# A change to a kernel

A Trainium2 kernel in Tile for eight cores. Each change is traced through the code before it is run; then its result is given, and at the end why.

## The inputs

From the reference program:

~~~python
D_MODEL = 1024
BATCH = 1
SEQ = 1024
DEPTH = 2
N_AB_LAYERS = (DEPTH + 1) // 2
N_C_LAYERS = DEPTH // 2
RG_WIDTH = D_MODEL
RG_BLOCKS = 8
RG_BLOCK_DIM = RG_WIDTH // RG_BLOCKS
RG_CONV = 4
RG_C = 8.0
HG_WIDTH = D_MODEL
HG_HEAD_DIM = 128
HG_HEADS = HG_WIDTH // HG_HEAD_DIM
HG_CHUNK = 64
AB_IN_WIDTH = 2 * RG_WIDTH + 4 * HG_WIDTH
AB_MIX_WIDTH = RG_WIDTH + HG_WIDTH
AB_SPLITS = [RG_WIDTH, 2 * RG_WIDTH, 2 * RG_WIDTH + HG_WIDTH,
             2 * RG_WIDTH + 2 * HG_WIDTH, 2 * RG_WIDTH + 3 * HG_WIDTH]
RW_WIDTH = 2 * D_MODEL
RW_HEAD_DIM = 64
RW_HEADS = RW_WIDTH // RW_HEAD_DIM
RW_LORA = 64
RMS_EPS = 1e-6
GN_EPS = 64e-5
kernel_name = "hybrid_rglru_hgrn2_rwkv7_trunk"
_first_inputs = setup_float32
_narrow_inputs = setup_float32
~~~

The reference program's inputs, by name, type and shape, before any split over the cores:

~~~text
x: bfloat16 [1, 1024, 1024]
ab_norm_g: bfloat16 [1, 1024]
ab_w_in: bfloat16 [1, 1024, 6144]
rg_conv_w: bfloat16 [1, 4, 1024]
rg_conv_b: bfloat16 [1, 1024]
rg_w_a: bfloat16 [1, 8, 128, 128]
rg_b_a: bfloat16 [1, 1024]
rg_w_x: bfloat16 [1, 8, 128, 128]
rg_b_x: bfloat16 [1, 1024]
rg_lambda: bfloat16 [1, 1024]
hg_lb_logits: bfloat16 [2, 1024]
hg_norm_g: bfloat16 [1, 128]
ab_w_out: bfloat16 [1, 2048, 1024]
c_norm_g: bfloat16 [1, 1024]
c_mu: bfloat16 [1, 6, 1024]
c_w_r: bfloat16 [1, 1024, 2048]
c_w_k: bfloat16 [1, 1024, 2048]
c_w_v: bfloat16 [1, 1024, 2048]
c_w_g: bfloat16 [1, 1024, 2048]
c_w0: bfloat16 [1, 2048]
c_w1: bfloat16 [1, 1024, 64]
c_w2: bfloat16 [1, 64, 2048]
c_a0: bfloat16 [1, 2048]
c_a1: bfloat16 [1, 1024, 64]
c_a2: bfloat16 [1, 64, 2048]
c_k_k: bfloat16 [1, 2048]
c_k_a: bfloat16 [1, 2048]
c_r_k: bfloat16 [1, 32, 64]
c_lnx_g: bfloat16 [1, 2048]
c_lnx_b: bfloat16 [1, 2048]
c_w_o: bfloat16 [1, 2048, 1024]
final_g: bfloat16 [1024]
~~~

## The kernel

This version passes the check below. Parts that the changes do not touch are left out, as marked.

~~~python
import math
from contextlib import ExitStack
from concourse import bass, mybir
from concourse import masks as cmasks
from concourse.libnrt import (
    TRN2_NUM_CORES_PER_NODE,
    PhysicalAddress,
    get_dma_mask_from_physical,
    logical_to_physical_core_id,
)
BF = mybir.dt.bfloat16
F32 = mybir.dt.float32
AF = mybir.ActivationFunctionType
OP = mybir.AluOpType
G8 = [list(range(8))]
AX = ("core_a", "core_b", "hbm")
W = 130
NEG = -math.exp(-0.5)
SLOTS = [1, 2, 4, 3, 5, 6, 7]
def input_shard_spec():
    return {
        "rg_conv_w": (None, None, AX),
# ... lines 23 to 43 left out
PA = [
# ... lines 45 to 52 left out
PB = [
# ... lines 54 to 84 left out
def flat_rows(ap, n):
    nd = len(ap.shape)
    f = ap[tuple(slice(None) for _ in range(nd))].flatten()
    return f.rearrange("(r f) -> r f", r=n)
def kernel(tc, ins, outs):
    nc = tc.nc
    V, S, P, T = nc.vector, nc.scalar, nc.gpsimd, nc.tensor
    pid = nc.partition_id()
    E = mybir.EngineType
    CORE3 = {E.Activation, E.DVE, E.PE, E.Pool}
    def mm(out, lhsT, rhs, start=True, stop=True):
        T.matmul(out, lhsT, rhs, start=start, stop=stop, skip_group_check=True)
    def act(out, in_, func, bias=None, scale=1.0, accum_out=None):
        kw = {}
        if bias is not None:
            kw["bias"] = bias
        if accum_out is not None:
            kw["accum_out"] = accum_out
        S.activation(out, in_, func, scale=scale, **kw)
    def ln_exp():
        S.preload_act_table_set("natural_log_exp_and_others")
    def exp_tanh():
        S.preload_act_table_set("exp_and_others")
    def warm(ps, src, n):
        for _ in range(n):
            mm(ps, ident[:], src)
    def flat(x):
        return x.rearrange("p a b -> p (a b)")
    def blk(x):
        return x.rearrange("p (c t) -> p c t", c=8)
    def blk4(x):
        return x.rearrange("p (c t) -> p c t", c=4)
    def a2a(out, in_, pattern, after=None):
        with tc.collective(replica_groups=G8, shared_outs=[out], sems=1) as cc:
            (recv,) = cc.sems
            inc = cc.remote_dma_broadcast_einops(out, in_, remote_sem=recv, **pattern)
            if after is not None:
                after()
            cc.wait_inc(recv, inc, acquire=[out])
    AG = dict(repeat="R p a f -> S p a R f")
    H = [slice(0, 512), slice(512, 1024)]
    HB = [slice(0, 4), slice(4, 8)]
    st_all = ExitStack()
    with st_all:
# ... lines 129 to 135 left out
        ident = cp.tile([128, 128], BF, name="ident")
        prowA = cp.tile([128, 128], BF, name="prowA")
        prowB = cp.tile([128, 128], BF, name="prowB")
        eps = cp.tile([128, 6], F32, name="eps")
        wrk = [wp.tile([128, 8, 256], BF, name=f"wrk{i}") for i in range(3)]
        wrk.append(wg_.tile([128, 8, 256], BF, name="wrk3"))
        lora1 = wp.tile([128, 8, 128], BF, name="lora1")
        lora2 = wp.tile([128, 256], BF, name="lora2")
        wab = wp.tile([128, 2, 128], BF, name="wab")
        wout = wop.tile([128, 16, 1024], BF, name="wout")
        xown = hp.tile([128, 1024], BF, name="xown")
        xh = hp.tile([8, 1024], BF, name="xh")
        esel = hp.tile([8, W], BF, name="esel")
        ish = hp.tile([128, W], BF, name="ish")
        yg = hp.tile([128, 2, 8, W], BF, name="yg")
        DM = hp.tile([128, 32, 128], BF, name="DM")
        DI = {2: 0, 1: 8, 4: 16, 0: 24}
        hT = rp.tile([128, 8, W], BF, name="hT")
        lT = rp.tile([128, 8, 128], BF, name="lT")
        xig = rp.tile([128, 8, 128], BF, name="xig")
        GG = [rp.tile([128, 8], F32, name=f"GG{p}") for p in range(2)]
        hc = rp.tile([128, 16], F32, name="hc")
        m2 = cp.tile([128, 256], BF, name="m2")
        mL = cp.tile([128, 128], BF, name="mL")
        ones = cp.tile([128, 128], BF, name="ones")
        obd = cp.tile([128, 128], BF, name="obd")
        obdh = cp.tile([128, 128], BF, name="obdh")
        cbd = cp.tile([128, 128], BF, name="cbd")
        bdm = cp.tile([128, 2, 128], BF, name="bdm")
        esrc = cp.tile([8, 9], BF, name="esrc")
        PC = {}
# ... lines 167 to 171 left out
        pcols = [cp.tile([128, npar[s_]], F32, name=f"pcol{s_}") for s_ in range(2)]
        def col(name, i=0, n=1):
            s_, o = PC[name]
            return pcols[s_][:, o + i : o + i + n]
        def diag(out, cols, n):
            P.affine_select(
                out=out,
                in_=cols.unsqueeze(2).broadcast_to([128, n, 128]),
                compare_op=OP.is_equal,
                fill=0.0,
                base=0,
                pattern=[[0, n], [-1, 128]],
                channel_multiplier=1,
            )
        lwstk, hpstk = ExitStack(), ExitStack()
        hph = hpstk.enter_context(tc.psum_pool(name="hph", bufs=1))
        with lwstk:
            lw = lwstk.enter_context(tc.sbuf_pool(name="l1w", bufs=1))
            win = [lw.tile([128, 8, 128], BF, name=f"win{j}") for j in range(6)]
            xnT = lw.tile([128, 8, 8, 128], BF, name="xnT")
            def ldw(j):
                nc.sync.dma_start(
                    out=win[j][:],
                    in_=ins["ab_w_in"][0, :, bass.ds(pid * 128 + j * 1024, 128)].rearrange("(k p) f -> p k f", p=128),
                )
# ... lines 197 to 200 left out
            ):
                gbc = xp.tile([128, 1024], BF, name="gbc")
                xn = xp.tile([128, 1024], BF, name="xn")
                xo = xp.tile([128, 8, 128], BF, name="xo")
# ... lines 205 to 229 left out
                ss = xp.tile([128, 1], F32, name="ss")
                rs = xp.tile([128, 1], F32, name="rs")
                junk = xp.tile([128, 1024], BF, name="junk")
# ... lines 233 to 235 left out
                tps = [xps.tile([128, 4, 128], BF, name="xps") for _ in range(2)]
# ... lines 237 to 242 left out
                wps = xps.tile([128, 512], F32, name="wps")
# ... lines 244 to 246 left out
                def later():
                    P.memset(win[1][0:1, 0, 0:1], 0.0)
# ... lines 249 to 273 left out
            hps = [hph.tile([128, 3, W], F32, name=f"hps{i}") for i in range(3)]
            def hview(d):
                return hps[d // 3][:, d % 3, :]
            def hmix(c):
                for d in range(8):
                    for R_ in range(8):
                        mm(hview(d), wout[:, c * 8 + R_, d * 128 : d * 128 + 128], yg[:, c, R_, :], start=False, stop=(R_ == 7 and c == 1))
# ... lines 281 to 284 left out
            ):
                def pt(shape=None, dt=F32):
                    return pp.tile(shape or [128, 512], dt, name="pp")
# ... lines 288 to 290 left out
                dg = lp.tile([128, 4, 128], BF, name="dg")
                diag(dg[:], col("rg_conv_w", 0, 4), 4)
                sc = lp.tile([128, 16], F32, name="sc")
# ... lines 294 to 310 left out
                def proj(j, n):
                    ps = pt()
                    for k in range(8):
                        mm(ps[:], win[j][:, k, :], flat(xnT[:, k])[:, H[n]], start=(k == 0), stop=(k == 7))
                    return ps
# ... lines 316 to 319 left out
                thf = lp.tile([128, 1024], F32, name="thf")
# ... lines 321 to 323 left out
                lf = lp.tile([128, 1024], F32, name="lf")
                ln_exp()
                act(lf[:], thf[:], AF.Ln, scale=sc[:, 8:9], bias=sc[:, 10:11])
                xa = lp.tile([128, 1028], BF, name="xa")
                P.memset(xa[:, 0:4], 0.0)
                ys = lp.tile([128, 2, 8, W], BF, name="ys")
                P.memset(ys[:, :, :, 0:2], 0.0)
                st = lp.tile([128, 8, 128], BF, name="st")
                P.memset(st[:, 0, :], 0.0)
                kf = lp.tile([128, 1024], F32, name="kf")
                cum = lp.tile([128, 1024], F32, name="cum")
# ... lines 335 to 347 left out
                sga = lp.tile([128, 1024], BF, name="sga")
                sgb = lp.tile([128, 1024], BF, name="sgb")
                def silu(dst, n, ps):
                    sg = lp.tile([128, 512], F32, name="sg", tag="sgrr", bufs=2)
                    act(sg[:], ps[:], AF.Tanh, scale=0.5)
                    V.scalar_tensor_tensor(dst[:, H[n]], sg[:], 1.0, ps[:], OP.add, OP.mult)
                xc = lp.tile([128, 1024], BF, name="xc")
# ... lines 355 to 359 left out
                cumn = lp.tile([128, 8, 128], F32, name="cumn")
                cb = blk(cum[:])
                V.tensor_tensor(cumn[:], cb, cb[:, :, 63:64].broadcast_to([128, 8, 128]), OP.subtract)
                gg = lp.tile([128, 8], F32, name="gg")
# ... lines 364 to 366 left out
                thr = lp.tile([128, 1024], F32, name="thr")
                thi = lp.tile([128, 1024], BF, name="thi")
# ... lines 369 to 375 left out
                ep = lp.tile([128, 8, 128], F32, name="ep")
                en = lp.tile([128, 8, 128], F32, name="en")
                tl = lp.tile([128, 1024], F32, name="tl")
                a = lp.tile([128, 1024], F32, name="a", tag="cum")
                asq = lp.tile([128, 1024], F32, name="asq", tag="lf")
                gx = lp.tile([128, 1024], F32, name="gx", tag="thf")
# ... lines 382 to 386 left out
                ki = lp.tile([128, 8, 128], BF, name="ki")
                ke = lp.tile([128, 7, 128], BF, name="ke")
# ... lines 389 to 391 left out
                qd = lp.tile([128, 8, 128], BF, name="qd")
# ... lines 393 to 400 left out
                vn = lp.tile([128, 8, 128], BF, name="vn")
# ... lines 402 to 408 left out
                ken = lp.tile([128, 7, 128], BF, name="ken")
# ... lines 410 to 414 left out
                sT = lp.tile([128, 8, 128], BF, name="sT")
# ... lines 416 to 422 left out
                hsf = lp.tile([128, 1024], F32, name="hsf", tag="lf")
# ... lines 424 to 451 left out
                for c4 in range(2):
                    o2 = lp.tile([128, 512], BF, name="o2", bufs=2)
# ... lines 454 to 456 left out
                    rr = lp.tile([128, 512], F32, name="rr", bufs=2)
# ... lines 458 to 461 left out
                for c4 in range(2):
                    t_ = lp.tile([128, 512], F32, name="t", tag="sgrr", bufs=2)
# ... lines 464 to 472 left out
                V.tensor_copy(ys[:, 1, 1:8, 1:2], ys[:, 1, 0:7, W - 1 : W])
                a2a(yg[:, 1], ys[:, 1], dict(rearrange="R p S f -> S p R f"))
                hmix(0)
        h2stk = ExitStack()
        hq = h2stk.enter_context(tc.sbuf_pool(name="hq", bufs=1, side="right"))
        lo = hq.tile([128, 128], BF, name="lo")
        xi = {i: hq.tile([128, 8, 128], BF, name=f"xi{i}") for i in (3, 0, 2, 1, 4)}
        xi[5] = xig
        vstk, tstk = ExitStack(), ExitStack()
        XV = {}
        with tc.psum_pool(name="ph", bufs=1) as ph, tc.manual_schedule(engines=CORE3):
            V.scalar_tensor_tensor(cbd[:], obd[:], -1.0 / 64, ident[:], OP.mult, OP.add)
            for p in range(2):
                V.tensor_scalar(hc[:, p : p + 1], col("c_w0", p), 0.5, None, OP.mult)
                V.tensor_scalar(hc[:, 2 + p : 3 + p], col("c_a0", p), 0.5, None, OP.mult)
                V.tensor_scalar(hc[:, 4 + p : 5 + p], col("c_k_a", p), 0.5, None, OP.mult)
                V.tensor_scalar(hc[:, 6 + p : 7 + p], col("c_k_a", p), -0.5, 1.0, OP.mult, OP.add)
                V.tensor_scalar(hc[:, 8 + p : 9 + p], col("c_lnx_g", p), 0.5, None, OP.mult)
                V.tensor_scalar(hc[:, 10 + p : 11 + p], col("c_lnx_b", p), 0.5, None, OP.mult)
            sps = ph.tile([128, 256], F32, name="sps")
            h2 = hq.tile([128, 8, W], BF, name="h2")
            hmix(1)
            for i in range(3):
                nd = 3 if i < 2 else 2
                act(h2[:, 3 * i : 3 * i + nd, :], hps[i][:, 0:nd], AF.Square)
            for d in range(8):
                mm(sps[:, 0:W], ones[:], h2[:, d, :], start=(d == 0), stop=(d == 7))
            wps2 = ph.tile([128, 4, 128], F32, name="lerp", bufs=3)
            warm(flat(wps2[:]), wout[:, 0, 0:512], 10)
            rsb = hq.tile([128, W], F32, name="rsb")
            act(rsb[:], sps[:, 0:W], AF.Ln, scale=1.0 / 1024, bias=eps[:, 0:1])
            act(rsb[:], rsb[:], AF.Exp, scale=-0.5)
            exp_tanh()
            u = hq.tile([128, 8, W], BF, name="u")
            dl = hq.tile([128, 8, 128], BF, name="dl")
            for n in range(2):
                for d in range(4 * n, 4 * n + 4):
                    V.scalar_tensor_tensor(u[:, d, :], hview(d), col("c_norm_g", d), rsb[:], OP.mult, OP.mult)
                V.tensor_tensor(dl[:, HB[n]], u[:, HB[n], 1:129], u[:, HB[n], 2:130], OP.subtract)
            def lerp(i, ns=(0, 1)):
                for n in ns:
                    ps = ph.tile([128, 4, 128], F32, name="lerp", bufs=3)
                    for d4 in range(4):
                        d = 4 * n + d4
                        mm(ps[:, d4, :], ident[:], u[:, d, 2:130], start=(d4 == 0), stop=False)
                        mm(ps[:, d4, :], DM[:, DI[i] + d, :], dl[:, d, :], start=False, stop=True)
                    (S.copy if n == 0 else V.tensor_copy)(xi[i][:, HB[n]], ps[:])
            def lerpv(i):
                for d in range(8):
                    V.scalar_tensor_tensor(xi[i][:, d, :], dl[:, d, :], col("c_mu", i * 8 + d), u[:, d, 2:130], OP.mult, OP.add)
            ostk.close()
            vp = vstk.enter_context(tc.sbuf_pool(name="l2v", bufs=1))
            tp = vstk.enter_context(tc.sbuf_pool(name="et", bufs=1))
            vpb = tstk.enter_context(tc.sbuf_pool(name="l2vb", bufs=1))
            tpb = tstk.enter_context(tc.sbuf_pool(name="etb", bufs=1))
            XV[2] = vpb.tile([128, 8, 8, 128], BF, name="xv2")
            XV[0] = vpb.tile([128, 8, 8, 128], BF, name="xv0")
            XV[3] = vp.tile([128, 8, 8, 128], BF, name="xv3")
            with tc.collective(replica_groups=G8, shared_outs=[XV[2][:], lT[:], XV[0][:], XV[3][:]], sems=5) as cc:
                incs = {}
                def send(i, out, in_, pattern):
                    incs[i] = cc.remote_dma_broadcast_einops(out, in_, remote_sem=cc.sems[i], **pattern)
                def recv(i, out):
                    cc.wait_inc(cc.sems[i], incs[i], acquire=[out])
                for n in range(2):
                    lerp(2, (n,))
                    send(n, XV[2][:, HB[n]], xi[2][:, HB[n]], AG)
                lerp(1)
                lerp(4)
                for d in range(8):
                    mm(sps[:, 0:128], lora1[:, d, :], xi[1][:, d, :], start=(d == 0), stop=(d == 7))
                act(lo[0:64, :], sps[0:64, 0:128], AF.Tanh)
                for d in range(8):
                    mm(sps[:, 128:256], lora1[:, d, :], xi[4][:, d, :], start=(d == 0), stop=(d == 7))
                S.copy(lo[64:128, :], sps[64:128, 128:256])
                recv(0, XV[2][:, HB[0]])
                send(2, lT[:], lo[:], dict(repeat="R p f -> S p R f"))
                lerp(0)
                send(3, XV[0][:], xi[0][:], AG)
                for i in range(3):
                    nd = 3 if i < 2 else 2
                    (S.copy if i % 2 == 0 else V.tensor_copy)(hT[:, 3 * i : 3 * i + nd, :], hps[i][:, 0:nd])
                lerpv(3)
                recv(1, XV[2][:, HB[1]])
                send(4, XV[3][:], xi[3][:], AG)
                recv(2, lT[:])
                lerpv(5)
                recv(3, XV[0][:])
                recv(4, XV[3][:])
        hpstk.close()
        h2stk.close()
        hstk.close()
        vgp = st_all.enter_context(tc.sbuf_pool(name="vg", bufs=1, side="right"))
        XV[5] = vgp.tile([128, 8, 8, 128], BF, name="xv5")
        a2a(XV[5][:], xi[5][:], AG)
        el = st_all.enter_context(tc.sbuf_pool(name="el", bufs=1, side="right", reuse_waits="tile"))
        gate = el.tile([128, 2, 1024], BF, name="gate")
        rk = el.tile([128, 2, 1024], BF, name="rk")
        AR = [el.tile([128, 8, 2, 128], BF, name=f"AR{p}") for p in range(2)]
        NB = [el.tile([128, 8, 128], BF, name=f"NB{p}") for p in range(2)]
        KI = [el.tile([128, 8, 128], BF, name=f"KI{p}") for p in range(2)]
        bonv = rk
        VP = el.tile([128, 8, 2, 3, 64], BF, name="VP")
        V.memset(VP[:, :, :, 1, :], 0.0)
        pstk = ExitStack()
        pp = pstk.enter_context(tc.psum_pool(name="pp2", bufs=8))
        pstk.enter_context(tc.manual_schedule(engines=CORE3))
        def proj2(ps, wi, p, xv, n):
            for k in range(8):
                mm(ps[:], wrk[wi][:, k, p * 128 : p * 128 + 128], flat(xv[:, k])[:, H[n]], start=(k == 0), stop=(k == 7))
        def pt2():
            return pp.tile([128, 512], F32, name="pp2")
        kr = [tp.tile([128, 1024], BF, name=f"kr{p}") for p in range(2)]
        ri = [tp.tile([128, 1024], BF, name=f"ri{p}") for p in range(2)]
        kk0 = [tp.tile([128, 1024], BF, name=f"kk0{p}") for p in range(2)]
        tha = [tp.tile([128, 1024], BF, name=f"tha{p}") for p in range(2)]
        Wp = [tp.tile([128, 8, 129], BF, name=f"Wp{p}") for p in range(2)]
        Wn = [tp.tile([128, 8, 128], BF, name=f"Wn{p}") for p in range(2)]
        sss = {}
        order = [(n, p) for n in range(2) for p in range(2)]
        pend = None
        def ssq(item):
            (n_, p_), ksq_ = item
            ps2 = pt2()
            mm(ps2[:], obd[:], ksq_[:])
            sss[(n_, p_)] = ps2
        def kmm(n, p, ks):
            if ks[0] == 0:
                kps[(n, p)] = pt2()
            ps = kps[(n, p)]
            for k in ks:
                mm(ps[:], wrk[0][:, k, p * 128 : p * 128 + 128], flat(XV[2][:, k])[:, H[n]], start=(k == 0), stop=(k == 7))
        def kev(n, p):
            hn = H[n]
            V.tensor_copy(kr[p][:, hn], kps[(n, p)][:])
            V.tensor_scalar(kk0[p][:, hn], kr[p][:, hn], col("c_k_k", p), None, OP.mult)
            ksq = tpb.tile([128, 512], BF, name="ksq", bufs=4)
            V.tensor_tensor(ksq[:], kk0[p][:, hn], kk0[p][:, hn], OP.mult)
            return ((n, p), ksq)
        def rinv(n, p):
            rl = tpb.tile([128, 512], F32, name="rl", bufs=2)
            act(rl[:], sss[(n, p)][:], AF.Ln)
            act(ri[p][:, H[n]], rl[:], AF.Exp, scale=-0.5)
        kps = {}
        lTf = flat(lT[:])
        th = []
        def lora_w():
            for p in range(2):
                t_ = tp.tile([128, 1025], F32, name="th", bufs=2)
                V.memset(t_[:, 0:1], 0.0)
                for n in range(2):
                    ps = pt2()
                    mm(ps[:], lora2[0:64, p * 128 : p * 128 + 128], lTf[0:64, H[n]])
                    act(t_[:, 1 + 512 * n : 513 + 512 * n], ps[:], AF.Tanh, bias=hc[:, p : p + 1], scale=0.5)
                th.append(t_)
        def lora_a():
            for n in range(2):
                for p in range(2):
                    ps = pt2()
                    mm(ps[:], lora2[64:128, p * 128 : p * 128 + 128], lTf[64:128, H[n]])
                    act(tha[p][:, H[n]], ps[:], AF.Tanh, bias=hc[:, 2 + p : 3 + p], scale=0.5)
        def wpart(n, p):
            cum = th[p]
            o_ = 512 * n
            V.tensor_tensor_scan(
                cum[:, o_ + 1 : o_ + 513],
                ones[:, 0:1].broadcast_to([128, 512]),
                cum[:, o_ + 1 : o_ + 513],
                0.0 if n == 0 else cum[:, 512:513],
                OP.add,
                OP.add,
            )
            cb = blk4(cum[:, o_ : o_ + 512])
            mid = cb[:, :, 64:65]
            cn = tp.tile([128, 4, 129], F32, name="cn", bufs=2)
            V.tensor_tensor(cn[:, :, 0:128], cb, mid.broadcast_to([128, 4, 128]), OP.subtract)
            V.tensor_tensor(cn[:, :, 128:129], blk4(cum[:, o_ + 1 : o_ + 513])[:, :, 127:128], mid, OP.subtract)
            ca = blk(cum[:, 0:1024])
            g_ = slice(0, 3) if n == 0 else slice(3, 7)
            g1 = slice(1, 4) if n == 0 else slice(4, 8)
            V.tensor_tensor(GG[p][:, g_].unsqueeze(2), ca[:, g1, 64:65], ca[:, g_, 64:65], OP.subtract)
            act(Wp[p][:, HB[n]], cn[:], AF.Exp, scale=0.5 * NEG)
            act(Wn[p][:, HB[n]], cn[:, :, 1:129], AF.Exp, scale=-0.5 * NEG)
            act(GG[p][:, g_], GG[p][:, g_], AF.Exp, scale=0.5 * NEG)
        def kpart(n, p):
            hn = H[n]
            d_ = {}
            def f1():
                kk = tp.tile([128, 512], BF, name="kk", bufs=2)
                V.scalar_tensor_tensor(kk[:], ri[p][:, hn], 1e12, kk0[p][:, hn], OP.min, OP.mult)
                d_["kk"] = kk
            def f2():
                kk = d_["kk"]
                nb = tp.tile([128, 512], BF, name="nb", bufs=2)
                V.tensor_scalar(nb[:], tha[p][:, hn], -0.5, -0.5, OP.mult, OP.add)
                V.tensor_tensor(nb[:], nb[:], kk[:], OP.mult)
                V.tensor_tensor(NB[p][:, HB[n]], blk4(nb[:]), Wn[p][:, HB[n]], OP.mult)
                V.tensor_tensor(AR[p][:, HB[n], 0, :], blk4(kk[:]), Wp[p][:, HB[n], 0:128], OP.mult)
            def f3():
                kaf = tp.tile([128, 512], BF, name="kaf", bufs=2)
                V.tensor_scalar(kaf[:], tha[p][:, hn], hc[:, 4 + p : 5 + p], hc[:, 6 + p : 7 + p], OP.mult, OP.add)
                V.tensor_tensor(kaf[:], kr[p][:, hn], kaf[:], OP.mult)
                V.tensor_tensor(KI[p][:, HB[n]], blk4(kaf[:]), Wn[p][:, HB[n]], OP.mult)
                d_["kaf"] = kaf
            def f4():
                V.tensor_tensor(rk[:, p, hn], rk[:, p, hn], d_["kaf"][:], OP.mult)
            return [f1, f2, f3, f4]
        def vpart(ps, c):
            for j in range(2):
                for k in range(8):
                    mm(ps[:, j, :], XV[3][:, k, c + j, :], wrk[2][:, k, :], start=(j == 0 and k == 0), stop=(k == 7))
            for j in range(2):
                S.copy(VP[:, c + j, :, 0:3:2, :], ps[:, j, :].rearrange("p (a h v) -> p a h v", a=2, h=2))
        r1 = tp.tile([128, 2, 512], BF, name="r1")
        def rlate(p):
            def f():
                V.tensor_tensor(AR[p][:, 4:8, 1, :], blk4(r1[:, p, :]), Wp[p][:, 4:8, 1:129], OP.mult)
                V.tensor_scalar(rk[:, p, 512:1024], r1[:, p, :], col("c_r_k", p), None, OP.mult)
            return f
        for p in range(2):
            kmm(0, p, range(4))
        lora_w()
        for p in range(2):
            kmm(0, p, range(4, 8))
        lora_a()
        wpart(0, 0)
        ks0 = [kev(0, p) for p in range(2)]
        for k_ in ks0:
            ssq(k_)
        ln_exp()
        for p in range(2):
            rinv(0, p)
        for p in range(2):
            kmm(1, p, range(8))
        wpart(0, 1)
        ks1 = [kev(1, p) for p in range(2)]
        kq = [kpart(0, p) for p in range(2)]
        for f in kq[0][0:3] + kq[1][0:3]:
            f()
        rps = [pt2() for _ in range(2)]
        for p in range(2):
            proj2(rps[p], 1, p, XV[0], 0)
        for k_ in ks1:
            ssq(k_)
        wpart(1, 0)
        for p in range(2):
            V.tensor_tensor(AR[p][:, HB[0], 1, :], blk4(rps[p][:]), Wp[p][:, HB[0], 1:129], OP.mult)
            act(rk[:, p, H[0]], rps[p][:], AF.Copy, scale=col("c_r_k", p))
        for p in range(2):
            kq[p][3]()
            rinv(1, p)
        for p in range(2):
            ps = pt2()
            proj2(ps, 1, p, XV[0], 1)
            S.copy(r1[:, p, :], ps[:])
        for c in (0, 2):
            vpart(pp.tile([128, 2, 256], F32, name="pp2"), c)
        pstk.close()
        tstk.close()
        wo2 = st_all.enter_context(tc.sbuf_pool(name="wo2", bufs=1, side="right"))
        oT = wo2.tile([128, 2, 8, 128], BF, name="oT")
        yT = wo2.tile([128, 2, 1024], BF, name="yT")
        NPQ = 3
        PQ = [[wo2.tile([128, 2, 2, 128], BF, name=f"PQ{i}{h}") for h in range(2)] for i in range(NPQ)]
# ... lines 737 to 739 left out
        St = wo2.tile([128, 2, 2, 128], BF, name="St")
        P.memset(St[:, 0], 0.0)
        late = {}
        def load_late():
# ... lines 744 to 746 left out
            wo = wo3.tile([128, 16, 1024], BF, name="wo")
# ... lines 748 to 752 left out
            fgb = wo3.tile([128, 1024], BF, name="fgb")
            nc.sync.dma_start(out=fgb[:], in_=ins["final_g"][:].unsqueeze(0).broadcast_to([128, 1024]))
            og = wo3.tile([128, 2, 8, 128], BF, name="og")
            fin = wo3.tile([128, 8, 1024], BF, name="fin_")
            late.update(wo=wo, fgb=fgb, og=og, fin=fin)
        with (
            tc.sbuf_pool(name="ck", bufs=3, side="right") as ck,
            tc.psum_pool(name="pr", bufs=3) as prp,
            tc.psum_pool(name="ps", bufs=5) as psp,
            tc.manual_schedule(engines=CORE3),
        ):
            B = [dict() for _ in range(8)]
            m2b = m2[:].unsqueeze(1).broadcast_to([128, 2, 256])
            mLb = mL[:].unsqueeze(1).broadcast_to([128, 2, 128])
            load = [0.0, 0.0]
            def pick(n):
                ca, cd = 50 + n * 0.84, 65 + n * 1.04
                if load[0] + ca <= load[1] + cd:
                    load[0] += ca
                    return 0
                load[1] += cd
                return 1
            def ev(out, in_, n):
                (S.copy if pick(n) == 0 else V.tensor_copy)(out, in_)
            def dve(n):
                load[1] += 65 + n * 1.04
            def hs(h):
                return slice(h * 64, h * 64 + 64)
            def vwin(c, p, h):
                return VP[:, c, p, h : h + 2, :].rearrange("p a b -> p (a b)")
            def pre(c):
                b = B[c]
                def s12(h, which):
                    def f():
                        key = "M1" if which == 0 else "M2"
                        if key not in b:
                            b[key] = ck.tile([128, 2, 2, 256], BF, name=key, bufs=5)
                        src = NB if which == 0 else KI
                        s = psp.tile([128, 2, 256], F32, name="ps")
                        for p in range(2):
                            mm(s[:, p, :], src[p][hs(h), c, :], AR[p][hs(h), c].rearrange("p a b -> p (a b)"), start=(p == 0))
                        dst = b[key][:, :, h]
                        if pick(512) == 0:
                            S.copy(dst, s[:])
                            P.affine_select(
                                out=dst.rearrange("p a (q t) -> p a q t", q=2),
                                in_=dst.rearrange("p a (q t) -> p a q t", q=2),
                                compare_op=OP.is_ge,
                                fill=0.0,
                                base=-1,
                                pattern=[[0, 2], [1, 2], [1, 128]],
                                channel_multiplier=-1,
                            )
                        else:
                            V.tensor_tensor(dst, s[:], m2b, OP.mult)
                    return f
                def s3(h):
                    def f():
                        if "X" not in b:
                            b["X"] = ck.tile([128, 2, 2, 128], BF, name="X", bufs=3)
                        s = psp.tile([128, 2, 128], F32, name="ps")
                        for p in range(2):
                            mm(s[:, p, :], AR[p][hs(h), c, 0, :], NB[p][hs(h), c, :], start=(p == 0))
                        V.tensor_tensor(b["X"][:, :, h], s[:], mLb, OP.mult)
                        dve(256)
                    return f
                def dgf():
                    b["dg"] = ck.tile([128, 2, 128], BF, name="dg", bufs=5)
                    for p in range(2):
                        diag(b["dg"][:, p : p + 1, :], GG[p][:, c : c + 1], 1)
                def bkf():
                    b["BK"] = ck.tile([128, 2, 2, 128], BF, name="BK", bufs=5)
                    s = psp.tile([128, 2, 2, 128], F32, name="ps")
                    for p in range(2):
                        mm(s[:, p, 0, :], NB[p][:, c, :], b["dg"][:, p, :], start=(p == 0))
                        mm(s[:, p, 1, :], KI[p][:, c, :], b["dg"][:, p, :], start=False)
                    ev(b["BK"][:], s[:], 512)
                return [s12(0, 0), s3(0), s12(1, 0), s3(1), s12(0, 1), s12(1, 1)], ([bkf] if c < 7 else []), dgf
            def r0(c):
                b = B[c]
                R = prp.tile([128, 2, 2, 128], F32, name="R")
# ... lines 834 to 840 left out
                Rs = ck.tile([128, 2, 2, 128], BF, name="Rs", bufs=5)
                ev(Rs[:], R[:], 512)
                b["Rs"] = Rs
            def level_a(c, lev):
# ... lines 845 to 847 left out
                if lev < 6:
                    nT = psp.tile([128, 2, 2, 128], F32, name="ps")
# ... lines 850 to 852 left out
                    XTn = ck.tile([128, 2, 2, 128], BF, name="XT", bufs=6)
                    ev(XTn[:], nT[:], 512)
                    if lev < 5:
                        nX = psp.tile([128, 2, 2, 128], F32, name="ps")
# ... lines 857 to 859 left out
                        Xn = ck.tile([128, 2, 2, 128], BF, name="Xn", bufs=5)
# ... lines 861 to 864 left out
            def level_b(c, lev):
# ... lines 866 to 870 left out
                if lev < 6:
                    Rn = ck.tile([128, 2, 2, 128], BF, name="Rs", bufs=5)
# ... lines 873 to 879 left out
            def post(c):
                b = B[c]
                def zf():
                    pq_ = b["PQ"]
                    z = psp.tile([128, 2, 128], F32, name="ps")
                    for p in range(2):
                        for h in range(2):
                            mm(z[:, p, :], pq_[h][:, p, 0, :], b["M1"][:, p, h, 128:256], start=(h == 0), stop=(h == 1))
                    b["Z"] = ck.tile([128, 2, 128], BF, name="Z")
                    for p in range(2):
                        V.tensor_tensor(b["Z"][:, p], z[:, p], AR[p][:, c, 1, :], OP.add)
                        dve(128)
                def mf():
                    pq_ = b["PQ"]
                    mt = psp.tile([128, 2, 128], F32, name="ps")
                    for p in range(2):
                        for h in range(2):
                            mm(mt[:, p, h * 64 : h * 64 + 64], pq_[h][:, p, 0, :], b["BK"][:, p, 0, h * 64 : h * 64 + 64], start=(p == 0 and h == 0), stop=True)
                    b["MT"] = ck.tile([128, 2, 128], BF, name="MT")
                    V.tensor_tensor(b["MT"][:], mt[:], b["dg"][:], OP.add)
                    dve(256)
                def sf():
                    pq_ = b["PQ"]
                    s_ = St[:, c % 2]
                    if c < 7:
                        sn = psp.tile([128, 2, 128], F32, name="ps")
                        for p in range(2):
                            for h in range(2):
                                mm(sn[:, p, hs(h)], b["BK"][:, p, 1, :], VP[:, c, p, 2 * h, :], start=(h == 0), stop=False)
                                mm(sn[:, p, hs(h)], b["BK"][:, p, 0, :], pq_[h][:, p, 1, hs(h)], start=False, stop=False)
                            mm(sn[:, p, :], b["MT"][:, p, :], s_[:, p, :], start=False, stop=True)
                        V.tensor_tensor(St[:, (c + 1) % 2], sn[:], bdm[:], OP.mult)
                        dve(256)
                def yf():
                    pq_ = b["PQ"]
                    s_ = St[:, c % 2]
                    y = psp.tile([128, 2, 128], F32, name="ps")
                    for p in range(2):
                        for h in range(2):
                            mm(y[:, p, :], vwin(c, p, h), b["M2"][:, p, h, 128:256], start=(h == 0), stop=False)
                            mm(y[:, p, :], pq_[h][:, p, 1, :], b["M1"][:, p, h, 128:256], start=False, stop=False)
                        mm(y[:, p, :], s_[:, p, :], b["Z"][:, p, :], start=False, stop=True)
                    ev(yT[:, :, c * 128 : c * 128 + 128], y[:], 256)
                return ([mf, zf, sf, yf]) if c < 7 else [zf, yf]
            def gpart(p, n):
                d_ = {}
                def f(j):
                    def g_():
                        if j == 0:
                            d_["ps"] = psp.tile([128, 512], F32, name="ps")
                        ps = d_["ps"]
                        for k in range(2 * j, 2 * j + 2):
                            mm(ps[:], wrk[3][:, k, p * 128 : p * 128 + 128], flat(XV[5][:, k])[:, H[n]], start=(k == 0), stop=(k == 7))
                        if j == 3:
                            sg = ck.tile([128, 512], F32, name="sg", bufs=1)
                            act(sg[:], ps[:], AF.Tanh, scale=0.5)
                            load[0] += 478
                            V.scalar_tensor_tensor(gate[:, p, H[n]], sg[:], 1.0, ps[:], OP.add, OP.mult)
                            dve(512)
                    return g_
                return [f(j) for j in range(4)]
            def bonus(p, n):
                d_ = {}
                def fa():
                    vt_ps = psp.tile([128, 4, 128], F32, name="ps")
                    for c4 in range(4):
                        c = 4 * n + c4
                        mm(vt_ps[:, c4, :], vwin(c, p, 0), ident[:], start=(c4 == 0), stop=False)
                        mm(vt_ps[:, c4, :], vwin(c, p, 1), ident[:], start=False, stop=True)
                    d_["vt"] = ck.tile([128, 512], BF, name="vt", bufs=2)
                    ev(d_["vt"][:], flat(vt_ps[:]), 512)
                def fb():
                    ps2 = psp.tile([128, 512], F32, name="ps")
                    mm(ps2[:], obdh[:], rk[:, p, H[n]])
                    V.tensor_tensor(bonv[:, p, H[n]], ps2[:], d_["vt"][:], OP.mult)
                    dve(512)
                return [fa, fb]
            def gn(c0, nc_):
                w_ = nc_ * 128
                sl = slice(c0 * 128, c0 * 128 + w_)
                d_ = {}
                def fa():
                    yc = psp.tile([128, 2, w_], F32, name="ps")
                    for p in range(2):
                        mm(yc[:, p, :], cbd[:], yT[:, p, sl], start=(p == 0))
                    y2 = ck.tile([128, 2, w_], BF, name="y2", bufs=1)
                    act(y2[:], yc[:], AF.Square)
                    load[0] += 478
                    d_.update(yc=yc, y2=y2)
                def fb():
                    vs = psp.tile([128, 2 * w_], F32, name="ps")
                    mm(vs[:], obd[:], flat(d_["y2"][:]))
                    rl = ck.tile([128, 2, w_], F32, name="rlg", bufs=1)
                    act(flat(rl[:]), vs[:], AF.Ln, scale=1.0 / 64, bias=eps[:, 1:2])
                    act(rl[:], rl[:], AF.Exp, scale=-0.5)
                    load[0] += 1000
                    yn = ck.tile([128, 2, w_], BF, name="yn", bufs=1)
                    V.tensor_tensor(yn[:], d_["yc"][:], rl[:], OP.mult)
                    dve(512)
                    d_["yn"] = yn
                def fc():
                    yn = d_["yn"]
                    for p in range(2):
                        V.tensor_scalar(yn[:, p], yn[:, p], hc[:, 8 + p : 9 + p], hc[:, 10 + p : 11 + p], OP.mult, OP.add)
                    V.tensor_tensor(yn[:], yn[:], bonv[:, :, sl], OP.add)
                    V.tensor_tensor(oT[:, :, c0 : c0 + nc_, :], yn[:].rearrange("p a (b c) -> p a b c", b=nc_), gate[:, :, sl].rearrange("p a (b c) -> p a b c", b=nc_), OP.mult)
                    load[1] += 1200
                return [fa, fb, fc]
            start = [(7 * c) // 3 for c in range(8)]
            queue = []
            def put(fs_, step):
                queue.extend((step * 6, f) for f in fs_)
            pres = [pre(c) for c in range(8)]
            for f in pres[0][0] + pres[1][0]:
                f()
            def vlate(c):
                d_ = {}
                def f(j):
                    def g_():
                        if j == 0:
                            d_["ps"] = psp.tile([128, 2, 256], F32, name="ps")
                        ps = d_["ps"]
                        for k in range(4 * (j % 2), 4 * (j % 2) + 4):
                            mm(ps[:, j // 2, :], XV[3][:, k, c + j // 2, :], wrk[2][:, k, :], start=(j == 0 and k == 0), stop=(k == 7))
                        if j == 3:
                            for i in range(2):
                                S.copy(VP[:, c + i, :, 0:3:2, :], ps[:, i, :].rearrange("p (a h v) -> p a h v", a=2, h=2))
                                load[0] += 264
                    return g_
                return [f(j) for j in range(4)]
            def dl_(f, ns_a, ns_d):
                def g_():
                    load[0] += ns_a
                    load[1] += ns_d
                    f()
                return g_
            kp = [[dl_(f, 0, 900) for f in kpart(1, p)] for p in range(2)]
            for c in range(3):
                pres[c][2]()
            put(pres[2][0], start[2] - 1)
            put(pres[0][1] + pres[1][1] + pres[3][0], start[3] - 1)
            put([dl_(lambda: wpart(1, 1), 1100, 2000), dl_(rlate(0), 0, 600)] + kp[0] + vlate(4), start[4] - 2)
            put([dl_(rlate(1), 0, 600)] + kp[1] + [pres[3][2], pres[4][2]], start[4] - 2)
            put(pres[4][0] + pres[2][1], start[4] - 1)
            put(vlate(6) + [pres[5][2]] + pres[5][0] + pres[3][1], start[5] - 1)
            put([load_late, exp_tanh] + gpart(0, 0) + gpart(1, 0) + gpart(0, 1) + gpart(1, 1) + [ln_exp], start[6] - 1)
            put(pres[4][1] + [pres[6][2]] + pres[6][0], start[6] - 1)
            ba, bb = bonus(0, 0), bonus(1, 0)
            put([ba[0], bb[0], pres[5][1][0], ba[1], bb[1], lambda: enable(0)], start[7] - 1)
            put(pres[7][0], start[7] - 1)
            bc, bd = bonus(0, 1), bonus(1, 1)
            put([bc[0], bd[0], pres[6][1][0], bc[1], bd[1], lambda: enable(1)], start[7] + 2)
            nstep = start[7] + 7
            done = [0]
# ... lines 1034 to 1037 left out
            def try_gn():
                while groups:
                    c0, n_ = groups[0]
                    if (c0 + n_ - 1) in posted and (c0 // 4) in enabled:
                        groups.pop(0)
                        fa, fb, fc = gn(c0, n_)
                        q1.extend([(1, fa), (3, fb), (3, fc)])
                    else:
                        return
            def enable(n):
                enabled.add(n)
                try_gn()
            def pop(pos):
                if q1 and pos - last1[0] >= q1[0][0]:
                    last1[0] = pos
                    q1.pop(0)[1]()
                cnt, best = 0, 0
                for dl_, _ in queue:
                    cnt += 1
                    left = max(1, dl_ - pos)
                    best = max(best, -(-cnt // left))
                for _ in range(best):
                    if queue:
                        queue.pop(0)[1]()
            for step in range(nstep):
# ... lines 1063 to 1067 left out
                for i, c in enumerate(act_c):
# ... lines 1069 to 1072 left out
                    if step == start[c] + 6:
                        fs_ = post(c)
                        q1.extend(zip((1, 1, 2, 1) if c < 7 else (1, 2), fs_))
                        posted.add(c)
                        try_gn()
            for _, f in queue:
# ... lines 1079 to 1091 left out
        ):
            fo = [po.tile([128, 512], F32, name=f"fo{n}") for n in range(2)]
            fs = fp.tile([128, 2], F32, name="fs")
            mine = fp.tile([128, 1024], BF, name="mine")
# ... lines 1096 to 1098 left out
            wps = po.tile([128, 512], F32, name="wps")
            warm(wps[:], wo[:, 0, 0:512], 10)
            for n in range(2):
# ... lines 1102 to 1104 left out
                jk = fp.tile([128, 512], BF, name="jk", bufs=2)
                act(jk[:], fo[n][:], AF.Square, accum_out=fs[:, n : n + 1])
            f1 = fp.tile([128, 1], F32, name="f1")
            V.tensor_tensor(f1[:], fs[:, 0:1], fs[:, 1:2], OP.add)
            f2 = fp.tile([128, 1], F32, name="f2")
# ... lines 1110 to 1120 left out
~~~

## The check

Each version is built for the chip and then run in the instruction-level simulator with its race detector on. The run must end, and the outputs must be finite and agree with the reference within bounds. A version can fail by a data race, a semaphore race, a deadlock, NaN or inf, wrong values, a read of memory that it has not written, or a refusal by the build. The simulator fills memory that was never written with NaN and refuses most reads of bytes that still belong to an earlier tile. Tile gives a tile its slot at its first write; tiles of one tag take their slots in the order in which the code first writes them, while other ready work may be reordered; a deadlock over slots is found when the kernel is built.

## Change 1, to the kernel above

~~~diff
--- before.py
+++ after.py
@@ -526,7 +526,7 @@
             vpb = tstk.enter_context(tc.sbuf_pool(name="l2vb", bufs=1))
             tpb = tstk.enter_context(tc.sbuf_pool(name="etb", bufs=1))
             XV[2] = vpb.tile([128, 8, 8, 128], BF, name="xv2")
-            XV[0] = vpb.tile([128, 8, 8, 128], BF, name="xv0")
+            XV[0] = vp.tile([128, 8, 8, 128], BF, name="xv0")
             XV[3] = vp.tile([128, 8, 8, 128], BF, name="xv3")
             with tc.collective(replica_groups=G8, shared_outs=[XV[2][:], lT[:], XV[0][:], XV[3][:]], sems=5) as cc:
                 incs = {}
@@ -564,7 +564,6 @@
         hstk.close()
         vgp = st_all.enter_context(tc.sbuf_pool(name="vg", bufs=1, side="right"))
         XV[5] = vgp.tile([128, 8, 8, 128], BF, name="xv5")
-        a2a(XV[5][:], xi[5][:], AG)
         el = st_all.enter_context(tc.sbuf_pool(name="el", bufs=1, side="right", reuse_waits="tile"))
         gate = el.tile([128, 2, 1024], BF, name="gate")
         rk = el.tile([128, 2, 1024], BF, name="rk")
@@ -573,7 +572,7 @@
         KI = [el.tile([128, 8, 128], BF, name=f"KI{p}") for p in range(2)]
         bonv = rk
         VP = el.tile([128, 8, 2, 3, 64], BF, name="VP")
-        V.memset(VP[:, :, :, 1, :], 0.0)
+        a2a(XV[5][:], xi[5][:], AG, after=lambda: P.memset(VP[:, :, :, 1, :], 0.0))
         pstk = ExitStack()
         pp = pstk.enter_context(tc.psum_pool(name="pp2", bufs=8))
         pstk.enter_context(tc.manual_schedule(engines=CORE3))
@@ -582,12 +581,14 @@
                 mm(ps[:], wrk[wi][:, k, p * 128 : p * 128 + 128], flat(xv[:, k])[:, H[n]], start=(k == 0), stop=(k == 7))
         def pt2():
             return pp.tile([128, 512], F32, name="pp2")
-        kr = [tp.tile([128, 1024], BF, name=f"kr{p}") for p in range(2)]
-        ri = [tp.tile([128, 1024], BF, name=f"ri{p}") for p in range(2)]
-        kk0 = [tp.tile([128, 1024], BF, name=f"kk0{p}") for p in range(2)]
-        tha = [tp.tile([128, 1024], BF, name=f"tha{p}") for p in range(2)]
-        Wp = [tp.tile([128, 8, 129], BF, name=f"Wp{p}") for p in range(2)]
-        Wn = [tp.tile([128, 8, 128], BF, name=f"Wn{p}") for p in range(2)]
+        def both(name, shape):
+            return {(n, p): (tpb if n == 0 else tp).tile(shape, BF, name=f"{name}{n}{p}") for n in range(2) for p in range(2)}
+        kr = both("kr", [128, 512])
+        ri = both("ri", [128, 512])
+        kk0 = both("kk0", [128, 512])
+        tha = both("tha", [128, 512])
+        Wp = both("Wp", [128, 4, 129])
+        Wn = both("Wn", [128, 4, 128])
         sss = {}
         order = [(n, p) for n in range(2) for p in range(2)]
         pend = None
@@ -604,15 +605,15 @@
                 mm(ps[:], wrk[0][:, k, p * 128 : p * 128 + 128], flat(XV[2][:, k])[:, H[n]], start=(k == 0), stop=(k == 7))
         def kev(n, p):
             hn = H[n]
-            V.tensor_copy(kr[p][:, hn], kps[(n, p)][:])
-            V.tensor_scalar(kk0[p][:, hn], kr[p][:, hn], col("c_k_k", p), None, OP.mult)
+            (S.copy if n == 0 else V.tensor_copy)(kr[n, p][:], kps[(n, p)][:])
+            V.tensor_scalar(kk0[n, p][:], kr[n, p][:], col("c_k_k", p), None, OP.mult)
             ksq = tpb.tile([128, 512], BF, name="ksq", bufs=4)
-            V.tensor_tensor(ksq[:], kk0[p][:, hn], kk0[p][:, hn], OP.mult)
+            V.tensor_tensor(ksq[:], kk0[n, p][:], kk0[n, p][:], OP.mult)
             return ((n, p), ksq)
         def rinv(n, p):
             rl = tpb.tile([128, 512], F32, name="rl", bufs=2)
             act(rl[:], sss[(n, p)][:], AF.Ln)
-            act(ri[p][:, H[n]], rl[:], AF.Exp, scale=-0.5)
+            act(ri[n, p][:], rl[:], AF.Exp, scale=-0.5)
         kps = {}
         lTf = flat(lT[:])
         th = []
@@ -630,7 +631,7 @@
                 for p in range(2):
                     ps = pt2()
                     mm(ps[:], lora2[64:128, p * 128 : p * 128 + 128], lTf[64:128, H[n]])
-                    act(tha[p][:, H[n]], ps[:], AF.Tanh, bias=hc[:, 2 + p : 3 + p], scale=0.5)
+                    act(tha[n, p][:], ps[:], AF.Tanh, bias=hc[:, 2 + p : 3 + p], scale=0.5)
         def wpart(n, p):
             cum = th[p]
             o_ = 512 * n
@@ -651,28 +652,28 @@
             g_ = slice(0, 3) if n == 0 else slice(3, 7)
             g1 = slice(1, 4) if n == 0 else slice(4, 8)
             V.tensor_tensor(GG[p][:, g_].unsqueeze(2), ca[:, g1, 64:65], ca[:, g_, 64:65], OP.subtract)
-            act(Wp[p][:, HB[n]], cn[:], AF.Exp, scale=0.5 * NEG)
-            act(Wn[p][:, HB[n]], cn[:, :, 1:129], AF.Exp, scale=-0.5 * NEG)
+            act(Wp[n, p][:], cn[:], AF.Exp, scale=0.5 * NEG)
+            act(Wn[n, p][:], cn[:, :, 1:129], AF.Exp, scale=-0.5 * NEG)
             act(GG[p][:, g_], GG[p][:, g_], AF.Exp, scale=0.5 * NEG)
         def kpart(n, p):
             hn = H[n]
             d_ = {}
             def f1():
-                kk = tp.tile([128, 512], BF, name="kk", bufs=2)
-                V.scalar_tensor_tensor(kk[:], ri[p][:, hn], 1e12, kk0[p][:, hn], OP.min, OP.mult)
+                kk = tp.tile([128, 512], BF, name="kk", bufs=1)
+                V.scalar_tensor_tensor(kk[:], ri[n, p][:], 1e12, kk0[n, p][:], OP.min, OP.mult)
                 d_["kk"] = kk
             def f2():
                 kk = d_["kk"]
-                nb = tp.tile([128, 512], BF, name="nb", bufs=2)
-                V.tensor_scalar(nb[:], tha[p][:, hn], -0.5, -0.5, OP.mult, OP.add)
+                nb = tp.tile([128, 512], BF, name="nb", bufs=1)
+                V.tensor_scalar(nb[:], tha[n, p][:], -0.5, -0.5, OP.mult, OP.add)
                 V.tensor_tensor(nb[:], nb[:], kk[:], OP.mult)
-                V.tensor_tensor(NB[p][:, HB[n]], blk4(nb[:]), Wn[p][:, HB[n]], OP.mult)
-                V.tensor_tensor(AR[p][:, HB[n], 0, :], blk4(kk[:]), Wp[p][:, HB[n], 0:128], OP.mult)
+                V.tensor_tensor(NB[p][:, HB[n]], blk4(nb[:]), Wn[n, p][:], OP.mult)
+                V.tensor_tensor(AR[p][:, HB[n], 0, :], blk4(kk[:]), Wp[n, p][:, :, 0:128], OP.mult)
             def f3():
                 kaf = tp.tile([128, 512], BF, name="kaf", bufs=2)
-                V.tensor_scalar(kaf[:], tha[p][:, hn], hc[:, 4 + p : 5 + p], hc[:, 6 + p : 7 + p], OP.mult, OP.add)
-                V.tensor_tensor(kaf[:], kr[p][:, hn], kaf[:], OP.mult)
-                V.tensor_tensor(KI[p][:, HB[n]], blk4(kaf[:]), Wn[p][:, HB[n]], OP.mult)
+                V.tensor_scalar(kaf[:], tha[n, p][:], hc[:, 4 + p : 5 + p], hc[:, 6 + p : 7 + p], OP.mult, OP.add)
+                V.tensor_tensor(kaf[:], kr[n, p][:], kaf[:], OP.mult)
+                V.tensor_tensor(KI[p][:, HB[n]], blk4(kaf[:]), Wn[n, p][:], OP.mult)
                 d_["kaf"] = kaf
             def f4():
                 V.tensor_tensor(rk[:, p, hn], rk[:, p, hn], d_["kaf"][:], OP.mult)
@@ -683,27 +684,21 @@
                     mm(ps[:, j, :], XV[3][:, k, c + j, :], wrk[2][:, k, :], start=(j == 0 and k == 0), stop=(k == 7))
             for j in range(2):
                 S.copy(VP[:, c + j, :, 0:3:2, :], ps[:, j, :].rearrange("p (a h v) -> p a h v", a=2, h=2))
-        r1 = tp.tile([128, 2, 512], BF, name="r1")
-        def rlate(p):
-            def f():
-                V.tensor_tensor(AR[p][:, 4:8, 1, :], blk4(r1[:, p, :]), Wp[p][:, 4:8, 1:129], OP.mult)
-                V.tensor_scalar(rk[:, p, 512:1024], r1[:, p, :], col("c_r_k", p), None, OP.mult)
-            return f
         for p in range(2):
             kmm(0, p, range(4))
         lora_w()
         for p in range(2):
             kmm(0, p, range(4, 8))
-        lora_a()
         wpart(0, 0)
         ks0 = [kev(0, p) for p in range(2)]
+        lora_a()
+        for p in range(2):
+            kmm(1, p, range(8))
         for k_ in ks0:
             ssq(k_)
         ln_exp()
         for p in range(2):
             rinv(0, p)
-        for p in range(2):
-            kmm(1, p, range(8))
         wpart(0, 1)
         ks1 = [kev(1, p) for p in range(2)]
         kq = [kpart(0, p) for p in range(2)]
@@ -714,19 +709,13 @@
             proj2(rps[p], 1, p, XV[0], 0)
         for k_ in ks1:
             ssq(k_)
-        wpart(1, 0)
         for p in range(2):
-            V.tensor_tensor(AR[p][:, HB[0], 1, :], blk4(rps[p][:]), Wp[p][:, HB[0], 1:129], OP.mult)
             act(rk[:, p, H[0]], rps[p][:], AF.Copy, scale=col("c_r_k", p))
+            V.tensor_tensor(AR[p][:, HB[0], 1, :], blk4(rps[p][:]), Wp[0, p][:, :, 1:129], OP.mult)
         for p in range(2):
             kq[p][3]()
             rinv(1, p)
-        for p in range(2):
-            ps = pt2()
-            proj2(ps, 1, p, XV[0], 1)
-            S.copy(r1[:, p, :], ps[:])
-        for c in (0, 2):
-            vpart(pp.tile([128, 2, 256], F32, name="pp2"), c)
+        vpart(pp.tile([128, 2, 256], F32, name="pp2"), 0)
         pstk.close()
         tstk.close()
         wo2 = st_all.enter_context(tc.sbuf_pool(name="wo2", bufs=1, side="right"))
@@ -1016,10 +1005,27 @@
             kp = [[dl_(f, 0, 900) for f in kpart(1, p)] for p in range(2)]
             for c in range(3):
                 pres[c][2]()
-            put(pres[2][0], start[2] - 1)
+            put(vlate(2) + pres[2][0], start[2] - 1)
             put(pres[0][1] + pres[1][1] + pres[3][0], start[3] - 1)
-            put([dl_(lambda: wpart(1, 1), 1100, 2000), dl_(rlate(0), 0, 600)] + kp[0] + vlate(4), start[4] - 2)
-            put([dl_(rlate(1), 0, 600)] + kp[1] + [pres[3][2], pres[4][2]], start[4] - 2)
+            def rlate(p):
+                d_ = {}
+                def f(j):
+                    def g_():
+                        if j == 0:
+                            d_["ps"] = psp.tile([128, 512], F32, name="ps")
+                        ps = d_["ps"]
+                        for k in range(2 * j, 2 * j + 2):
+                            mm(ps[:], wrk[1][:, k, p * 128 : p * 128 + 128], flat(XV[0][:, k])[:, H[1]], start=(k == 0), stop=(k == 7))
+                        if j == 3:
+                            act(rk[:, p, H[1]], ps[:], AF.Copy, scale=col("c_r_k", p))
+                            V.tensor_tensor(AR[p][:, HB[1], 1, :], blk4(ps[:]), Wp[1, p][:, :, 1:129], OP.mult)
+                            load[0] += 571
+                            dve(512)
+                    return g_
+                return [f(j) for j in range(4)]
+            put([dl_(lambda: wpart(1, 0), 1100, 2000), dl_(lambda: wpart(1, 1), 1100, 2000)], start[3] - 1)
+            put(rlate(0) + kp[0] + vlate(4), start[4] - 2)
+            put(rlate(1) + kp[1] + [pres[3][2], pres[4][2]], start[4] - 2)
             put(pres[4][0] + pres[2][1], start[4] - 1)
             put(vlate(6) + [pres[5][2]] + pres[5][0] + pres[3][1], start[5] - 1)
             put([load_late, exp_tanh] + gpart(0, 0) + gpart(1, 0) + gpart(0, 1) + gpart(1, 1) + [ln_exp], start[6] - 1)
~~~

### Trace

1. The hunks, in order.
 - `XV[0]` (16,384 B per partition) moves from `vpb` to `vp`.
 - `a2a(XV[5]...)` moves below the `el` tiles. The `VP` memset goes from Vector to Pool, as `after`.
 - Six tile families are split by half: n=0 in `tpb`, n=1 in `tp`, keyed `[n, p]`.
 - `kev`, `rinv`, `lora_a`, `wpart` and `kpart` are re-indexed. `kev` n=0 evacuates on Scalar. `kk` and `nb` drop to one buffer.
 - `r1` and the old `rlate` go. `lora_a`, `kmm(1)` and `wpart(1, 0)` move. The second `proj2` of `XV[0]` and `vpart(2)` leave the `pp2` phase.
 - `vlate(2)`, a four-part `rlate` on `ps` banks and `wpart(1, 0)` join the chunk queue.

2. Space, with tiles rounded to 32 B. `vp` gains 16,384. In `tp`, five families fall from 4,096 to 2,048 (−10,240). `Wp` falls from 2×2,080 to 2×1,056 (−2,048). `kk` and `nb` lose 1,024 each, and `r1` loses 2,048. That is −16,384, so `vp` plus `tp` stay equal. `vpb` plus `tpb` change by −16,384 + 10,240 + 2,112 = −4,032. Neither the peak nor the footprint after `tstk.close()` grows.

3. Lifetime of `XV[0]`: is it read after its pool closes? Its new last read is `flat(XV[0][:, k])[:, H[1]]` in `rlate(1)`. `vp` hangs on `vstk`. No printed line closes `vstk`; lines 744-746 of `load_late` are left out. `load_late` stands in the queue behind `rlate(1)` and `vlate(6)`, and `queue.pop(0)` is first in, first out. `vlate(6)` already reads `XV[3]` of the same pool, later than `rlate(1)`. `wrk[1]` shares `wp` with `wrk[2]`, which `vlate` also reads.

4. n=0 tiles after `tstk.close()`: the last readers are `kpart(0, p)` f1 to f3 and the `AR[p][:, HB[0], 1, :]` product, all written above the close. The queue uses only `kpart(1, p)`, `wpart(1, p)` and `Wp[1, p]`, which live in `tp`. `ri[1, p]` is filled by `rinv(1, p)`, from `sss` of `ssq(ks1)`, before the close. Names such as `kk000` and `kk` do not collide.

5. Pool memset: `VP[:, :, :, 1, :]` is SBUF, which GpSimd may write. The `S.copy` writes planes 0 and 2, so the bytes are disjoint. `vwin` reads plane 1, and Tile orders that read after the memset. The send reads `xig` in `rp`, not an `el` tile. The old tenants of VP's region finish with the `sems=5` collective, whose `recv(0..4)` calls stand earlier, so the memset does not wait on this `a2a`'s own arrival. The earlier `later()` has the same Pool-inside-collective form.

6. Eight `pp2` banks, in order of first write:
 - 0-1 k00, k01; 2-5 `lora_w`; 6-9 `lora_a`; 10-11 k10, k11
 - 12-13 ssq of n=0; 14-15 `rps`; 16-17 ssq of n=1; 18 `vpart`

 Does any tile need a bank whose release is written later? Tile 8 needs tile 0, freed by the Scalar copy in `kev(0, 0)`, written above. Tile 10 needs tile 2, freed by a `lora_w` Tanh. Tiles 12-13 need 4-5, 14-15 need 6-7 (the `lora_a` Tanh), and 16-17 need 8-9. Tile 18 needs 10, freed by `V.tensor_copy` in `kev(1, 0)`. Every release precedes its need, even with strict rotation.

7. Engine order around `kev(0, p)`: Scalar runs the `lora_w` Tanhs, three Exps of `wpart(0, 0)`, the copies, then the `lora_a` Tanhs. The Exps need Vector's `cn` and `GG`, queued before Vector's `kk0` work, which needs the copies. There is no cycle. All the Tanhs precede `ln_exp()`, and Exp is in both sets by the Trainium skill's ScalarE page.

8. Single `kk`: f1(0,0), f2(0,0), f3, then f1(0,1) in `kq[0][0:3] + kq[1][0:3]`. f2 is the last reader of `kk` and `nb`, so one slot is enough. `kaf` keeps two buffers, which f4 needs because both wait until after `rps`. In the queue all of `kp[0]` precedes `kp[1]`.

9. Shapes: `Wp[0, p][:, :, 1:129]` is [128,4,128] against `blk4(rps[p][:])`, [128,4,128]. The `rlate` product has one PSUM and one SBUF input, within the PSUM page's limit of one. Scalar and Vector both read that bank, and Tile serializes a same-bank pair. The `start=(k == 0)` matmul covers all 512 columns. The page warns that reads on two engines collide, and that serialization is what closes it.

10. Producers in the queue. `GG[p][:, 3:7]` comes from `wpart(1, p)`, items 19-20. `pres[3][2]` and `pres[4][2]`, items 41-42, read columns 3 and 4. The initial dgf calls read columns 0-2, written by `wpart(0, p)`. `rlate(p)` follows `wpart(1, p)` and precedes `kp[p]`, so `rk` H[1] is written before f4 multiplies it. `pres[4][0]`, items 43-48, reads `AR` 4 after both. `vlate(2)`, items 1-4, has deadline 18; chunk 2 starts at step 4, position 24.

11. Does the longer queue move a `ck` tile ahead of the release it needs? There are 42 items by position 42, 49 by 48, 61 by 60 and 88 by 78, so `pop` takes two per call early, then one. The step loop's pop positions are partly left out. Two calls per active chunk gives about 24 items after step 3, 46 after step 5 and 52 after step 6. Then `M1` of chunk 5 (item 55) falls near position 44. It needs `M1` of chunk 0, last read by `yf`. `post(0)` enters q1 in step 6 at chunk 0's turn, near 37. Delays 1, 1, 2, 1 place `yf` near 42, and q1 pops ahead of the queue. Six calls per step gives about 45 against 42. The old queue placed this tile near 43-44, so the margin does not shrink.

12. `X` with three buffers: chunk 3's `X` is item 14, about position 6 to 14. It needs chunk 0's, whose natural use is level 0 of step 0. `level_a` is partly left out, so its reads are not printed. Item 54, dg of chunk 5, needs dg(0), last read by `mf` near 38.

13. Five `ps` banks: does an `rlate` tile starve the chain? Items 21-24 and 33-36 run two per call, so each tile is held over two or three calls, while `gpart` holds the same kind of tile over about four. FIFO order allows only one such held tile at a time, and `gn`'s `yc` comes much later. Other `ps` tiles printed here are evacuated in the function that fills them.

14. Weighing: no printed line yields an unwritten read, a dead tile, an illegal operand or a slot cycle. The riskiest new access is `rlate` reading `XV[0]` and `Wp[1, p]` in the chunk phase. It is closed by their place in `vp` and `tp` and by the queue order ahead of `load_late`. What remains open is bank pressure from `rlate` with the step loop partly unseen. The forecast is a pass.

Verdict before the run: it passes the check (chance of passing: 86 in 100).

### Result

The version passed the check.

## Why change 1 passed

A near version deadlocked:

~~~text
concourse.bass_interp.DeadlockException: Deadlock detected!
Tile kaf_1222 (needed by I-1223, InstTensorScalarPtr from kernel.py::674) is waiting for a slot of tag 'kaf' (without tag= or offset=, a tile's tag is its name) of pool 'et' (bufs=1); all of that tag's slots are held by kaf_1211.
If the tiles on a line above must be live at the same time, raise bufs= for their tag or give some of them another tag.
Core 0, ins I-1224, InstTensorTensor from kernel.py::675 deadlocked waiting for instruction I-1223, InstTensorScalarPtr from kernel.py::674 to complete in instruction I-1224
[cut]
~~~

From that version to this one:

~~~diff
--- before.py
+++ after.py
@@ -671,5 +671,5 @@
                 V.tensor_tensor(AR[p][:, HB[n], 0, :], blk4(kk[:]), Wp[n, p][:, :, 0:128], OP.mult)
             def f3():
-                kaf = tp.tile([128, 512], BF, name="kaf", bufs=1)
+                kaf = tp.tile([128, 512], BF, name="kaf", bufs=2)
                 V.tensor_scalar(kaf[:], tha[n, p][:], hc[:, 4 + p : 5 + p], hc[:, 6 + p : 7 + p], OP.mult, OP.add)
                 V.tensor_tensor(kaf[:], kr[n, p][:], kaf[:], OP.mult)
~~~

The risk was the cut in buffers inside `kpart`. `for f in kq[0][0:3] + kq[1][0:3]` runs f1 to f3 for both p before either `kq[p][3]()`. So both `kaf` tiles are live together: f4 reads `d_["kaf"]` only in the later loop, after the `rps` products. The line that keeps this right is `kaf = tp.tile([128, 512], BF, name="kaf", bufs=2)`, which the change leaves alone.

In the near version it says `bufs=1`, and its message names the rest: `kaf_1222` waits for the tag's only slot, held by `kaf_1211`. The reader that would release `kaf_1211`, `kq[0][3]()`, is written after the second tile's first write, on the same Vector queue; I-1224, the product in that second f3, then waits for I-1223. The rule comes from the message, the stated slot rule (a slot comes at first write, in code order) and `tc.manual_schedule(engines=CORE3)`, which keeps Vector in the written order.

`kk` and `nb` do go to one buffer safely: their last reads are in f2, which ends before the next p's f1. In the queue all of `kp[0]`, f4 included, precedes `kp[1]`.

On a chip. No chip run of this version is shown, and a pass in the simulator leaves that open.

The trace in hindsight. The forecast was right. Step 8 decided it: "`kaf` keeps two buffers, which f4 needs" is the difference from the near version. One sentence of step 13 is too wide: `vlate` also holds its `ps` tile over four queue items, and only the fourth evacuates it. The step's first in, first out argument covers that tile too, so no conclusion changes. Steps 3, 11 and 12 leaned on left-out lines (`load_late`, the step loop, `level_a`), and the queue positions in 11 and 12 are estimates. The pass settles, for the simulator, the doubts about `M1`, `X` and `dg` slots and about `ps` pressure from `rlate`. Step 5's claim that the memset does not wait on this `a2a`'s arrival also follows from a settled fact: the wait declared by `cc.wait_inc` executes nothing by default, so it holds no engine itself; this core's later users of `XV[5]` wait, and the memset, written ahead of it, is not one of them.

To carry over. When a change cuts `bufs` for tiles made in staged closures, find each tile's last reader in the order the stages are actually called, and check that it stands before the first write that needs its slot: with one buffer, the next first write of that tag.
